# A change to a kernel

A Trainium2 kernel in raw Bass. Each change is traced through the code before it is run; then its result is given, and at the end why.

## The inputs

From the reference program:

~~~python
D_MODEL = 1024
BATCH = 1
SEQ = 256
DEPTH = 2
GRID_W = 64
CTX_LEN = 256
EPS = 1e-6
A_WIDTH = 512
A_GROUPS = 4
A_GROUP_DIM = A_WIDTH // A_GROUPS
A_CHUNK = 128
B_HEADS = 8
B_Q_LORA = 384
B_KV_LORA = 256
B_NOPE = 64
B_ROPE = 32
B_VDIM = 64
B_BLOCK = 128
ROPE_BASE = 10000.0
ROPE_FREQS = B_ROPE // 4
MLA_SCALE = (B_NOPE + B_ROPE) ** -0.5
C_HEADS = 8
C_HEAD = 64
C_WIDTH = C_HEADS * C_HEAD
C_DECAY_LORA = 64
C_AAA_LORA = 64
C_GATE_LORA = 128
C_N_DIR = 2
C_GN_EPS = 64e-5
DECAY_SCALE = 0.6065306597126334
B_COLS = B_Q_LORA + B_KV_LORA + B_ROPE
C_COLS = 3 * C_WIDTH + C_N_DIR * C_DECAY_LORA + C_N_DIR * C_AAA_LORA + C_GATE_LORA
A_COLS = 2 * A_WIDTH
G_COLS = 3 * D_MODEL
IN_COLS = B_COLS + C_COLS + A_COLS + G_COLS
Q_SL = slice(0, B_Q_LORA)
KV_SL = slice(B_Q_LORA, B_Q_LORA + B_KV_LORA)
KR_SL = slice(B_Q_LORA + B_KV_LORA, B_COLS)
C_SL = slice(B_COLS, B_COLS + C_COLS)
A_SL = slice(B_COLS + C_COLS, B_COLS + C_COLS + A_COLS)
N_EXPERTS = 16
TOP_K = 2
~~~

The reference program's inputs, by name, type and shape:

~~~text
x: float32 [1, 256, 1024]
c: float32 [1, 1024]
ctx: float32 [1, 256, 1024]
c_ctx: float32 [1024]
mod_w: float32 [2, 1024, 6144]
mod_b: float32 [2, 6144]
norm1_g: float32 [2, 1024]
norm2_g: float32 [2, 1024]
w_in: float32 [2, 1024, 6688]
a_v_gain: float32 [2, 512]
a_ws: float32 [2, 4, 128, 128]
a_bs: float32 [2, 4, 128]
b_q_norm: float32 [2, 384]
b_w_uq: float32 [2, 384, 768]
b_kv_norm: float32 [2, 256]
b_w_ukv: float32 [2, 256, 1024]
c_mu: float32 [2, 1920]
c_w0: float32 [2, 2, 512]
c_w2: float32 [2, 2, 64, 512]
c_a0: float32 [2, 2, 512]
c_a2: float32 [2, 2, 64, 512]
c_g2: float32 [2, 128, 512]
c_k_k: float32 [2, 512]
c_k_a: float32 [2, 512]
c_r_k: float32 [2, 8, 64]
c_gn_g: float32 [2, 512]
c_gn_b: float32 [2, 512]
w_up_a: float32 [2, 512, 1024]
w_up_b: float32 [2, 512, 1024]
w_up_c: float32 [2, 512, 1024]
w_o: float32 [2, 1024, 1024]
router_w: float32 [1024, 16]
router_b: float32 [16]
moe_w1: float32 [2, 16, 1024, 512]
moe_w3: float32 [2, 16, 1024, 512]
moe_w2: float32 [2, 16, 512, 1024]
final_g: float32 [1024]
~~~

## The kernel

This version passes the check below. Parts that the changes do not touch are left out, as marked.

~~~python
from contextlib import ExitStack
import numpy as np
import concourse.bass as bass
from concourse import mybir
F32 = mybir.dt.float32
ACT = mybir.ActivationFunctionType
ALU = mybir.AluOpType
AX = mybir.AxisListType
P = 128
DEPTH = 2
D = 1024
KT = D // P
CTX = 256
LAT = 256
TOK = CTX + LAT
NT = TOK // P
# ... lines 17 to 21 left out
NOPE, ROPE, VD = 64, 32, 64
QK = NOPE + ROPE
QL, KVL = 384, 256
MLA_SCALE = float((NOPE + ROPE) ** -0.5)
CW = 512
CH = 64
STEPS = TOK // CH
HS = 4
HU = 2
# ... lines 31 to 42 stand in the diff
    d, t = row // CH, row % CH
    same = d[:, None] == d[None, :]
    fwd = d[:, None] == 0
    before = np.where(fwd, t[:, None] < t[None, :], t[:, None] > t[None, :]) & same
    equal = np.eye(P, dtype=bool)
# ... lines 48 to 53 stand in the diff
    c[C_NDT] = -(before & block).astype(np.float32)
    c[C_ND] = c[C_NDT].T
    c[C_NO] = -(before & ~block).astype(np.float32).T
    for dd in range(2):
        for half in range(2):
            for i in range(CH):
                c[C_S00 + 2 * dd + half, dd * CH + i, half * CH + i] = 1.0
# ... lines 61 to 70 left out
def rope_tables():
    nf = ROPE // 4
    tok = np.arange(LAT)
    pos = np.stack([tok // 64, tok % 64], 0).astype(np.float32)
    inv = np.power(np.float32(10000.0), -np.arange(nf, dtype=np.float32) / nf)
    out = np.zeros((P, 2, LAT), np.float32)
    for ax in range(2):
        ang = pos[ax][None, :] * inv[:, None]
        for half in range(2):
            r = ax * 2 * nf + half * nf
            out[64 + r:64 + r + nf, 0] = np.cos(ang)
            out[96 + r:96 + r + nf, 1] = np.sin(ang) * (-1.0 if half == 0 else 1.0)
    return out
SHARED = {
# ... lines 85 to 103 stand in the diff
class Signals:
    def __init__(self, ctx, nc, known):
        self.ctx, self.nc, self.known = ctx, nc, known
        self.sems, self.count, self.at = {}, {}, {}
    def sem(self, name):
        name = SEMAPHORE.get(name, name)
        if name not in self.sems:
            self.sems[name] = self.ctx.enter_context(self.nc.semaphore(name))
            self.count[name] = 0
        return self.sems[name]
    def out(self, name, *key, by=1):
        s = self.sem(name)
# ... lines 116 to 119 left out
    def skip(self, name, n):
        self.sem(name)
        self.count[name] += n
    def got(self, name, *key):
        value = self.known[(name, *key)] if self.known is not None else 1
        return self.sem(name), value
# ... lines 126 to 149 left out
def build(nc, w, out, known):
    with ExitStack() as ctx:
        def sb(name, shape):
            return ctx.enter_context(nc.sbuf_tensor(name, shape, F32))
        sg = Signals(ctx, nc, known)
        OUT, GOT = sg.out, sg.got
# ... lines 156 to 159 left out
        con = sb("con", [P, NCONST, P])
        small = sb("small", [P, 150])
        vec = sb("vec", [P, NVEC])
        rep = sb("rep", [P, 4, CW])
        lora = sb("lora", [P, 3, CW])
        misc = sb("misc", [P, 2, CW])
        bias2 = misc[0:2, :, :]
        cs = misc[:, 0, :].rearrange("p (a t) -> p a t", a=2)
        bs = sb("bs", [P, 4, P])
        ws = sb("ws", [P, 4, P])
        rw = sb("rw", [P, KT, NE])
        rb = sb("rb", [P, NE])
        cc = sb("cc", [P, KT, 2])
        ca = sb("ca", [P, KT, 2])
        mod = sb("mod", [P, 48, 2])
        gain = sb("gain", [P, 2, KT, 2])
        mu2 = sb("mu2", [P, 2, 15])
        eps = sb("eps", [P, 2])
# ... lines 178 to 184 stand in the diff
        def view(at, *dims):
            n = int(np.prod(dims))
            a = arena[:, at:at + n]
            if len(dims) == 2:
# ... lines 189 to 231 left out
        at = view(4096, 4, 512)
        vsq = view(6144, 512)
        mg = view(0, KT, 512)
        sgm = view(4096, 2, 3, 512)
# ... lines 236 to 245 stand in the diff
            return CTX if l == DEPTH - 1 else 0
        def chunk_start(c, d):
            n = CTX // CH
# ... lines 249 to 251 left out
        def in_turn(make):
            flows = [make(s) for s in range(2)]
            done = False
            while not done:
                for f in flows:
# ... lines 257 to 264 stand in the diff
            sp.dma_start(x[:, :, :], w["x"]).then_inc(*OUT("x_in", by=16))
            for dst, name in ((con[:, :, :], "con"), (small[:, :], "small"), (cs[64:P, :, :], "cs"), (rw[:, :, :], "rw"),
                              (rb[:, :], "rb"), (cc[:, :, :], "cc")):
# ... lines 268 to 299 stand in the diff
        @block.tensor
        def _(pe):
            def weights(*key):
                pe.wait_ge(*GOT(f"slot{slot_of[key]}", *key))
                return ring[:, slot_of[key], :]
# ... lines 305 to 311 stand in the diff
                mm.then_inc(*OUT("norm_summed", l, which))
            def full(dst, wt, rhs, n, t0):
                for k in range(n):
                    mm = pe.matmul(dst, wt[:, k * P:(k + 1) * P], rhs[:, k, t0:TOK], start=(k == 0), stop=(k == n - 1))
                return mm
# ... lines 317 to 323 stand in the diff
                    for q in range(4):
                        wt = weights("mod", l, 4 * n + q)
                        for i in range(2):
# ... lines 327 to 329 left out
                        mm.then_inc(*OUT("chunk_used", "mod", l, 4 * n + q))
                for j in range(48):
                    if j % 4 == 0:
                        pe.wait_ge(*GOT("mod_row", l, j // 4))
# ... lines 334 to 339 stand in the diff
                    wt = weights("zc", l, i)
                    if i >= 2:
                        pe.wait_ge(*GOT("raw_copied", l, i - 2))
                    full(ps[:, i % 2, :], wt, h, KT, 0).then_inc(*OUT("chunk_used", "zc", l, i))
                for f in range(4):
# ... lines 345 to 347 left out
                    pe.matmul(ps[:, 2 + f % 2, :], C(C_BONE), kks[:, f % 2, :], start=True, stop=True) \
                        .then_inc(*OUT("kk_summed", l, f))
# ... lines 350 to 598 left out
            def gmlp(l):
# ... lines 600 to 602 left out
                for i in range(4):
                    wt = weights("zu", l, i)
                    if i >= 2:
                        pe.wait_ge(*GOT("u_gelu", l, i - 2))
                    full(ps[:, 4 + i % 2, t0:TOK], wt, h, KT, t0).then_inc(*OUT("chunk_used", "zu", l, i))
# ... lines 608 to 614 left out
                pe.wait_ge(*GOT("v_normed", l, NT - 1))
                pe.wait_ge(*GOT("u_gelu", l, 3))
                for g in range(4):
# ... lines 618 to 620 left out
                    mm.then_inc(*OUT("mixed", l, g))
            def merge(l):
                t0 = t0_of(l)
                pe.wait_ge(*GOT("ya_done", l, 3))
                pe.wait_ge(*GOT("v_normed", l, NT - 1))
                for j in range(KT):
                    for g in range(3):
                        wt = weights("gate", l, j, g)
                        if j:
                            pe.wait_ge(*GOT("gated", l, j - 1, g))
                        full(ps[:, g, t0:TOK], wt, h, KT, t0).then_inc(*OUT("chunk_used", "gate", l, j, g))
                    for g in range(3):
# ... lines 633 to 635 left out
                        if j:
                            pe.wait_ge(*GOT("merged", l, j - 1, 4))
                        for k in range(4):
                            mm = pe.matmul(ps[:, 3 + g, t0:TOK], wt[:, at_ + k * P:at_ + (k + 1) * P], y[:, 4 * g + k, t0:TOK],
                                           start=(k == 0), stop=(k == 3))
                        if g:
                            mm.then_inc(*OUT("chunk_used", "up", l, j, g // 2))
                pe.wait_ge(*GOT("merged", l, KT - 1, 4))
# ... lines 644 to 650 stand in the diff
                pe.wait_ge(*GOT("h_done", l, 1))
                for t in range(t0 // P, NT):
                    for k in range(KT):
# ... lines 654 to 693 stand in the diff
                rwkv_inputs(l)
                in_turn(lambda s: rwkv_flow(l, s))
                rwkv_readout(l)
                attention_inputs(l)
# ... lines 698 to 705 left out
        def _(act):
            def A_(o, i, f, **kw):
                return act.activation(o, i, f, **kw)
            def norm(l, which):
# ... lines 710 to 720 stand in the diff
                act.wait_ge(*GOT("norm_summed", l, which))
                act.wait_ge(*GOT("eps_set"))
                A_(rt[:, t0:], ps[:, 7, t0:], ACT.Sqrt, bias=eps[:, 0:1], scale=1.0 / D).then_inc(*OUT("norm_rooted", l, which))
                if l == DEPTH:
                    return
                for k in range(KT):
                    act.wait_ge(*GOT("x_scaled", l, which, k))
                    for s in range(t0 // CTX, 2):
                        v = h[:, k, s * CTX:(s + 1) * CTX]
                        ins = A_(v, v, ACT.Identity, scale=gain[:, which, k, s:s + 1],
                                bias=mod[:, 24 * which + k, s:s + 1])
                        ins.then_inc(*(OUT("h_done", l, which) if k == KT - 1 and s == 1 else OUT("h_part", l, which, k, s)))
            def copy(o, i):
                return A_(o, i, ACT.Copy)
            def rwkv_inputs(l):
# ... lines 736 to 743 left out
                for f in range(4):
                    act.wait_ge(*GOT("kk_clamped", l, f))
                    A_(kks[:, f % 2, :], kks[:, f % 2, :], ACT.Sqrt).then_inc(*OUT("kk_rooted", l, f))
# ... lines 747 to 751 left out
            def rwkv_step(l, c, s):
# ... lines 753 to 769 left out
                for q in range(2):
                    A_(t.tok[q], ps[:, C_, q * 256:(q + 1) * 256], ACT.Tanh, scale=0.5).then_inc(*OUT("tanhed", *k, q))
# ... lines 772 to 777 left out
                A_(t.tok[4], ps[:, D_, 0:256], ACT.Exp, scale=DECAY).then_inc(*OUT("exps", *k, 0))
                A_(t.tok[3], ps[:, D_, 256:512], ACT.Exp, scale=-DECAY).then_inc(*OUT("exps", *k, 1))
                A_(t.tok[2], ps[:, D_, 0:256], ACT.Exp, scale=-DECAY).then_inc(*OUT("exps", *k, 2))
                A_(t.end, ps[:, C_, 0:HS], ACT.Exp, scale=-DECAY).then_inc(*OUT("exps", *k, 3))
# ... lines 782 to 838 left out
            def attention_inputs(l):
# ... lines 840 to 851 left out
                for hh in range(HEADS):
                    act.wait_ge(*(GOT("q_made", l, hh) if hh % 2 == 0 else GOT("chunk_used", "uq", l, hh // 2)))
                    copy(qt[0:64, hh, t0:], ps[0:64, 4 + hh % 2, t0:]).then_inc(*OUT("q_kept", l, hh))
                for hh in range(HEADS):
                    act.wait_ge(*(GOT("k_made", l, hh) if hh < HEADS - 1 else GOT("chunk_used", "uk", l, 0)))
                    copy(kt_[0:64, hh, :], ps[0:64, 6 + hh % 2, :]).then_inc(*OUT("k_kept", l, hh))
                for i in range(NT):
                    act.wait_ge(*(GOT("v_made", l, i) if i < NT - 1 else GOT("chunk_used", "uv", l, 0)))
                    copy(vt[:, i, :], ps[:, i, :]).then_inc(*OUT("v_stored", l, i))
            def attention(l):
                pairs = attention_pairs(l)
                def probabilities(n):
# ... lines 864 to 870 left out
                    for q in range(2):
                        A_(pr[:, n % 2, q, 0:nk * P], ps[:, n % 2 * 2 + q, 0:nk * P], ACT.Exp, scale=MLA_SCALE,
                          bias=st[:, 32 + n % 2 * 8 + q:33 + n % 2 * 8 + q],
                          accum_out=st[:, 34 + n % 2 * 8 + q:35 + n % 2 * 8 + q]).then_inc(*OUT("prob", l, n, q))
                def keep(n):
# ... lines 876 to 884 left out
                    copy(y[r, 4 + hh // 2, s * CTX:(s + 1) * CTX], ps[r, 6 + n % 2, 0:256]).then_inc(*OUT("yb_kept", l, n))
# ... lines 886 to 890 left out
            def gmlp(l):
                t0 = t0_of(l)
                for i in range(4):
                    act.wait_ge(*GOT("chunk_used", "zu", l, i))
                    A_(ut[:, i, t0:], ps[:, 4 + i % 2, t0:], ACT.Gelu_apprx_tanh).then_inc(*OUT("u_gelu", l, i))
                act.wait_ge(*GOT("chunk_used", "zv", l, 3))
                for t in range(t0 // P, NT):
                    A_(vg[:, t, :], ps[:, t, :], ACT.Gelu_apprx_tanh).then_inc(*OUT("v_gelu", l, t))
                for t in range(t0 // P, NT):
                    act.wait_ge(*GOT("v_gelu", l, t))
                    if t > t0 // P:
                        act.wait_ge(*GOT("v_sq", l, t - 1))
                    A_(vsq, vg[:, t, :], ACT.Square, accum_out=st[:, 48 + t:49 + t]).then_inc(*OUT("v_sq", l, t))
                act.wait_ge(*GOT("v_sq", l, NT - 1))
                A_(st[:, 52 + t0 // P:56], st[:, 48 + t0 // P:52], ACT.Sqrt, bias=eps[:, 0:1], scale=1.0 / CW) \
                    .then_inc(*OUT("v_rooted", l))
            def merge(l):
                t0 = t0_of(l)
                for j in range(KT):
                    for g in range(3):
                        act.wait_ge(*GOT("chunk_used", "gate", l, j, g))
                        if j >= 2:
                            act.wait_ge(*GOT("merged", l, j - 2, 4))
                        elif j == 0 and g == 0:
                            act.wait_ge(*GOT("ya_done", l, 3))
# ... lines 916 to 941 stand in the diff
            act.wait_ge(*GOT("const_in"))
            A_(ca[:, :, :], cc[:, :, :], ACT.Silu).then_inc(*OUT("cond_ready"))
            for l in range(DEPTH):
# ... lines 945 to 957 left out
        def _(dve):
# ... lines 959 to 962 left out
            def norm(l, which):
                t0 = 0 if l < DEPTH and which == 0 else CTX if l == DEPTH else t0_of(l)
                V.wait_ge(*GOT("norm_rooted", l, which))
                V.reciprocal(rt[:, t0:], rt[:, t0:]).then_inc(*OUT("norm_rs", l, which))
                V.wait_ge(*GOT("norm_rs", l, which))
                for k in range(KT):
                    if l == DEPTH:
                        V.scalar_tensor_tensor(out=h[:, k, 0:LAT], in0=x[:, k, CTX:], scalar=vec[:, V_FG + k:V_FG + k + 1],
                                               in1=rt[:, t0:], op0=ALU.mult, op1=ALU.mult).then_inc(*OUT("out_ready"))
                    else:
                        TT(h[:, k, t0:], x[:, k, t0:], rt[:, t0:], ALU.mult).then_inc(*OUT("x_scaled", l, which, k))
            def modulation(l):
# ... lines 975 to 981 stand in the diff
                for q, (m, g) in enumerate(((8, V_N1), (32, V_N2))):
                    V.scalar_tensor_tensor(out=gain[:, q, :, :], in0=mod[:, m:m + 8, :], scalar=1.0,
                                           in1=vec[:, g:g + 8].unsqueeze(2).to_broadcast([P, 8, 2]),
                                           op0=ALU.add, op1=ALU.mult).then_inc(*OUT("mod_step", l, q))
                mu = vec[:, V_MU:V_MU + 15]
                V.tensor_scalar(mu2[:, 0, :], mu, 0.5, None, ALU.mult).then_inc(*OUT("mod_step", l, 2))
                V.tensor_scalar(mu2[:, 1, :], mu, -1.0, 1.0, ALU.mult, ALU.add).then_inc(*OUT("mod_ready", l))
            def rwkv_inputs(l):
                V.wait_ge(*GOT("x_scaled", l, 0, KT - 1))
                V.memset(view(MB, 1032), 0.0).then_inc(*OUT("raw_clear", l))
                V.memset(rt[:, :], 0.0).then_inc(*OUT("lora_clear", l))
# ... lines 993 to 995 left out
                for i in range(15):
# ... lines 997 to 1000 left out
                    TT(s_, r[:, :, 0:256], r[:, :, 2:258], ALU.add).then_inc(*OUT("z_sides", l, i))
# ... lines 1002 to 1011 left out
                for f in range(4):
# ... lines 1013 to 1016 left out
                    V.wait_ge(*GOT("kk_summed", l, f))
# ... lines 1018 to 1131 left out
                    V.tensor_reduce(st[:, 8:16], heads(ps[:, 0, :]), AX.X, ALU.add).then_inc(*OUT("ro", l, i, 0))
                    V.tensor_copy(st[:, 24:32], ps[:, 1, 0:8]).then_inc(*OUT("ro", l, i, 1))
                    V.wait_ge(*GOT("ro", l, i, 1))
                    V.tensor_scalar(st[:, 8:16], st[:, 8:16], 1.0 / HD, None, ALU.mult).then_inc(*OUT("ro", l, i, 2))
# ... lines 1136 to 1141 left out
                    V.tensor_reduce(st[:, 16:24], heads(tok[:, 2, :]), AX.X, ALU.add).then_inc(*OUT("var_done", l, i))
# ... lines 1143 to 1151 left out
            def attention_inputs(l):
# ... lines 1153 to 1174 left out
                for hh in range(HEADS):
                    V.wait_ge(*(GOT("q_made", l, hh) if hh % 2 == 0 else GOT("chunk_used", "uq", l, hh // 2)))
                    V.wait_ge(*(GOT("kr_made", l) if hh == 0 else GOT("q_roped", l, hh - 1)))
                    if t0 == 0:
                        V.tensor_copy(qt[64:96, hh, 0:CTX], ps[64:96, 4 + hh % 2, 0:CTX]).then_inc(*OUT("q_mid", l, hh))
                    rope(ps[:, 4 + hh % 2, :], qt[64:96, hh, CTX:], "q", l, hh).then_inc(*OUT("q_roped", l, hh))
            def attention(l):
# ... lines 1182 to 1192 left out
                for n in range(len(pairs)):
# ... lines 1194 to 1198 left out
                    V.reciprocal(st[:, c0 + 2:c0 + 4], st[:, c0 + 2:c0 + 4]).then_inc(*OUT("sum_inv", l, n))
# ... lines 1200 to 1204 left out
            def gmlp(l):
                t0 = t0_of(l)
                V.wait_ge(*GOT("v_rooted", l))
                s_ = st[:, 52 + t0 // P:56]
                V.reciprocal(s_, s_).then_inc(*OUT("v_inv", l))
                V.wait_ge(*GOT("v_inv", l))
                for t in range(t0 // P, NT):
                    V.tensor_scalar(vg[:, t, :], vg[:, t, :], st[:, 52 + t:53 + t], None, ALU.mult) \
                        .then_inc(*OUT("v_normed", l, t))
                for g in range(4):
                    V.wait_ge(*GOT("mixed", l, g))
                    o = at[:, g, t0:].rearrange("p (t i) -> p t i", i=P)
                    n = NT - t0 // P
                    V.scalar_tensor_tensor(out=o, in0=ps[:, 4 + g, t0:].rearrange("p (t i) -> p t i", i=P),
                                           scalar=vec[:, V_AVG + g:V_AVG + g + 1],
                                           in1=bs[:, g:g + 1, :].to_broadcast([P, n, P]), op0=ALU.mult, op1=ALU.add) \
                        .then_inc(*OUT("mix_biased", l, g))
                    V.wait_ge(*GOT("mix_biased", l, g))
                    TT(y[:, g, t0:], at[:, g, t0:], ut[:, g, t0:], ALU.mult).then_inc(*OUT("ya_done", l, g))
            def merge(l):
                t0 = t0_of(l)
                for j in range(KT):
                    V.wait_ge(*GOT("chunk_used", "up", l, j, 1))
                    V.wait_ge(*GOT("gated", l, j, 2))
                    o = mg[:, j, t0:]
                    for g in range(3):
                        s_ = sgm[:, j % 2, g, t0:]
                        TT(s_ if g else o, ps[:, 3 + g, t0:], s_, ALU.mult).then_inc(*OUT("merged", l, j, g))
                    for g in (1, 2):
                        V.wait_ge(*GOT("merged", l, j, g + 1))
                        TT(o, o, sgm[:, j % 2, g, t0:], ALU.add).then_inc(*OUT("merged", l, j, 2 + g))
                for j in range(KT):
                    V.wait_ge(*GOT("chunk_used", "wo", l, j))
                    for s in range(t0 // CTX, 2):
# ... lines 1239 to 1245 stand in the diff
                G = n * NG
                def grp(t):
                    return t[:, a:, :].rearrange("p t (g e) -> p (t g) e", e=EPG)
                rank = small[:, 2 + P + NE:2 + P + NE + EPG]
                dec = rank.unsqueeze(1).to_broadcast([P, G, EPG])
                m = rt[:, 0:16 * 8].rearrange("p (m g) -> p m g", g=16)
                step = [0]
                def run(ins):
                    step[0] += 1
                    ins.then_inc(*OUT("route", l, step[0]))
                    V.wait_ge(*GOT("route", l, step[0]))
                def over(i, e=EPG):
                    return m[:, i, 0:G].unsqueeze(2).to_broadcast([P, G, e])
# ... lines 1259 to 1264 left out
                V.wait_ge(*GOT("scored", l))
# ... lines 1266 to 1268 left out
                top(grp(pick), 1, grp(second))
                run(TT(m[:, 2, 0:G], m[:, 0, 0:G], m[:, 1, 0:G], ALU.add))
                def rows(i):
                    return m[:, i, 0:G].rearrange("p (t g) -> p t g", g=NG)
                dg = rank.unsqueeze(1).to_broadcast([P, n, NG])
                def wide(i):
                    return m[:, i, 0:n].unsqueeze(2).to_broadcast([P, n, NG])
                run(V.tensor_reduce(m[:, 3, 0:n], rows(2), AX.X, ALU.max))
                run(TT(rows(4), rows(2), wide(3), ALU.is_equal))
                run(TT(rows(4), rows(4), dg, ALU.mult))
# ... lines 1279 to 1319 stand in the diff
            for l in range(DEPTH):
                modulation(l)
                norm(l, 0)
# ... lines 1323 to 1334 left out
        def _(pool):
# ... lines 1336 to 1339 left out
            def run(ins, *key):
                ins.then_inc(*OUT(*key))
                last.append(key)
# ... lines 1343 to 1473 left out
~~~

## The check

Each version is built for the chip and then run in the instruction-level simulator with its race detector on. The run must end, and the outputs must be finite and agree with the reference within bounds. A version can fail by a data race, a semaphore race, a deadlock, NaN or inf, wrong values, a read of memory that it has not written, or a refusal by the build. The simulator fills memory that was never written with NaN and refuses most reads of bytes that still belong to an earlier tile.

## Change 1, to the kernel above

~~~diff
--- before.py
+++ after.py
@@ -31,12 +31,13 @@
 NE, NG, EPG, DE = 16, 4, 4, 512
 RING = 4
 SLOT = 1024
-XL = KT + NE * KT
+CAP = P
+FAR = 4096.0
 V_N1, V_N2, V_MODB, V_QN, V_KVN, V_AVG, V_MU, V_KK, V_FG = 0, 8, 16, 64, 67, 69, 73, 88, 92
 NVEC = 100
 ZR, ZK, ZV, ZKK, ZW, ZA, ZG = 0, 4, 8, 12, 16, 17, 18
-(C_ID, C_ONE, C_BONE, C_NDT, C_MS, C_MI, C_ND, C_NO, C_S00, C_S01, C_S10, C_S11) = range(12)
-NCONST = 12
+(C_ID, C_ONE, C_BONE, C_NDT, C_MS, C_MI, C_ND, C_NO, C_S00, C_S01, C_S10, C_S11, C_TRI, C_IOTA) = range(14)
+NCONST = 14
 def constants():
     c = np.zeros((NCONST, P, P), np.float32)
     row = np.arange(P)
@@ -48,6 +49,8 @@
     block = (t[:, None] // 16) == (t[None, :] // 16)
     c[C_ID] = equal
     c[C_ONE] = 1.0
+    c[C_TRI] = row[:, None] < row[None, :]
+    c[C_IOTA] = row[None, :]
     c[C_BONE] = same
     c[C_MS] = before
     c[C_MI] = before | equal
@@ -85,19 +88,19 @@
     "products_of_inverse": "p_nt2 p_n2 p_nt3 p_n4 p_nt4 p_x4 p_n8 p_x8 p_h p_ht p_x p_ht2 p_ht3 p_tt",
     "products_of_chain": "p_r p_u p_s p_o turned gram tokens_turned logits cums",
     "products_of_attention": "q_made k_made v_made scores prob_turned attended zb_summed",
-    "products_of_rest": "norm_summed kk_summed read yc_turned mixed routed comb_turned mod_turned",
+    "products_of_rest": "norm_summed kk_summed read yc_turned mixed routed mod_turned row_turned placed",
     "inverse_kept_by_act": "n2_kept n4_kept nt4_kept n8_kept h_kept x_kept ht2_kept tt_kept ar_kept bg_in",
     "chain_kept_by_act": "r_kept u_kept o_kept exps tanhed lora_in",
     "attention_by_act": "zb_kept zb_squared zb_rooted q_kept k_kept v_stored prob pt_kept yb_kept",
     "inputs_by_act": "squared norm_rooted h_done h_part raw_copied kk_rooted cond_ready zg_done mod_row",
     "readout_by_act": "var_rooted yc_kept",
-    "gmlp_by_act": "u_gelu v_gelu v_sq v_rooted scored gated",
+    "gmlp_by_act": "u_gelu v_gelu v_sq v_rooted scored gated row_kept",
     "inverse_by_dve": "nt2_kept x2_done x4_done xt_done ht_kept w_done masked bg_kept",
     "chain_by_dve": "sig_done kka kd_half kd_done bonus_a bonus_b bonus_kept operand state_sum state_new v_kept",
     "attention_by_dve": "zb_inv zb_scaled rope_sin rope_cos kr_ctx q_mid kr_made kr_spread q_roped max_raw max_done sum_inv prob_scaled",
     "inputs_by_dve": "norm_rs x_scaled mod_sum mod_step mod_ready raw_clear lora_clear state_clear z_sides z_half z_mixed kk_raw "
                      "kk_squared kk_clamped kk_inv kk_done blocks_clear eps_half eps_set out_ready",
-    "readout_by_dve": "ro var_done yc_done v_inv v_normed mix_biased ya_done merged route comb_done",
+    "readout_by_dve": "ro var_done yc_done v_inv v_normed mix_biased ya_done merged route mask_done",
     "step_by_pool": "staged ar_in x1_done x1b_done w1_done w2_done",
 }
 SEMAPHORE = {n: g for g, names in SHARED.items() for n in names.split()}
@@ -178,7 +181,7 @@
         st = sb("st", [P, 64])
         rt = sb("rt", [P, 512])
         arena = sb("arena", [P, 24640])
-        cmb = sb("cmb", [NE, TOK])
+        passes = ctx.enter_context(nc.sbuf_tensor("passes", [P, 1], mybir.dt.int32))
         ps = ctx.enter_context(nc.psum_tensor("ps", [P, 8, 512], F32))
         def C(i):
             return con[:, i, :]
@@ -236,10 +239,21 @@
         mt = view(7168, 512)
         w13 = view(0, 2, KT, 1024)
         w2 = view(16384, 2, 4, 1024)
-        he = y[:, 0:8, :].rearrange("p (u f) t -> p u f t", u=2)
-        sil = y[:, 8:10, :]
-        cb = y[:, 10:12, :]
-        cmask = rt
+        hb = h[:, :, :].rearrange("p k t -> p (k t)")
+        htok = y[:, 0:8, :].rearrange("p (n a) t -> p n (a t)", a=2)
+        xg = [hb[:, u * 1024:(u + 1) * 1024] for u in range(2)]
+        pk = [hb[:, 2048 + u * 512:2560 + u * 512].rearrange("p (n s) -> p n s", s=CAP) for u in range(2)]
+        back = [hb[:, 3072 + u * 512:3584 + u * 512] for u in range(2)]
+        het = [y[:, 8 + u, :] for u in range(2)]
+        he = [y[:, 10 + u, :] for u in range(2)]
+        ye = [rep[:, 2 * u:2 * u + 2, :] for u in range(2)]
+        pkw = lora[:, 0, :].rearrange("p (n s) -> p n s", s=CAP)
+        sil = [lora[:, 1 + u, :] for u in range(2)]
+        slots = bs[:, 0, :]
+        wsf = ws[:, :, :].rearrange("p g i -> p (g i)")
+        score, sel, pick, first, second, comb, mask, place = \
+            (wsf[:, 64 * i:64 * i + 64].rearrange("p (t e) -> p t e", e=NE) for i in range(8))
+        x_final = {}
         loads = [q for l in range(DEPTH) for q in stream(l, w)]
         slot_of = {key: i % RING for i, (key, _, _) in enumerate(loads)}
         def t0_of(l):
@@ -257,8 +271,6 @@
                     done = next(f, True) is True
         def attention_pairs(l):
             return [(s, hh) for s in (range(2) if l < DEPTH - 1 else range(1, 2)) for hh in range(HEADS)]
-        score, sel, pick, first, second, comb = \
-            (y[:, 4, 64 * i:64 * i + 64].rearrange("p (t e) -> p t e", e=NE) for i in range(6))
         block = ctx.enter_context(nc.Block())
         @block.sync
         def _(sp):
@@ -268,32 +280,36 @@
                 sp.dma_start(dst, w[name]).then_inc(*OUT("const_in", by=16))
             n = 0
             for l in range(DEPTH):
-                if l:
-                    sp.wait_ge(*GOT("h_done", l - 1, 1))
-                for dst, name in ((vec[:, :], "vec"), (rep[:, :, :], "rep"), (lora[:, :, :], "lora"),
-                                  (bias2[:, :, :], "bias2"), (bs[:, :, :], "bs"), (ws[:, :, :], "ws")):
-                    sp.dma_start(dst, w[name][l]).then_inc(*OUT("param_in", l, by=16))
                 while n < len(loads) and loads[n][0][1] == l:
                     key, src, size = loads[n]
                     if n >= RING:
                         sp.wait_ge(*GOT("chunk_used", *loads[n - RING][0]))
                     sp.dma_start(ring[:, n % RING, 0:size], src).then_inc(*OUT(f"slot{n % RING}", *key, by=16))
                     n += 1
-                sp.wait_ge(*GOT("x_added", l, KT - 1))
+                    if key == ("mod", l, 5):
+                        if l:
+                            sp.wait_ge(sg.sem(f"x_added{l - 1}"), x_final[l - 1, "sp"])
+                            sp.wait_ge(sg.sem(f"slots_moved{l - 1}"), passes_sp)
+                        for dst, name in ((vec[:, :], "vec"), (rep[:, :, :], "rep"), (lora[:, :, :], "lora"),
+                                          (bias2[:, :, :], "bias2"), (bs[:, :, :], "bs"), (ws[:, :, :], "ws")):
+                            sp.dma_start(dst, w[name][l]).then_inc(*OUT("param_in", l, by=16))
+                sp.wait_ge(*GOT(f"x_added{l}", KT - 1))
                 sp.wait_ge(*GOT("norm_summed", l, 1))
-                for u in range(2):
-                    sp.dma_start(w13[:, u, :, :], w["w13"][l, u]).then_inc(*OUT(f"w13_in{u}", l, by=16))
-                    sp.dma_start(w2[:, u, :, :], w["w2"][l, u]).then_inc(*OUT(f"w2_in{u}", l, by=16))
-                later13 = w["w13"][l].rearrange("(i u) p k n -> i u p k n", u=2)[1:]
-                later2 = w["w2"][l].rearrange("(i u) p k n -> i u p k n", u=2)[1:]
-                with sp.Fori(0, NE // 2 - 1, 1) as i:
+                sp.wait_ge(*GOT("passes_set", l))
+                passes_sp = sp.value_load(passes[0:1, 0:1], min_val=1, max_val=TOK // CAP)
+                x_final[l, "sp"] = passes_sp * (NE * KT) + KT
+                pairs13 = w["w13"][l].rearrange("(i u) p k n -> i u p k n", u=2)
+                pairs2 = w["w2"][l].rearrange("(i u) p k n -> i u p k n", u=2)
+                with sp.Fori(0, passes_sp, 1) as p:
+                    sp.wait_ge(sg.sem(f"x_added{l}"), p * (NE * KT) + KT)
                     for u in range(2):
-                        sp.wait_ge(sg.sem("y_done"), i * 16 + (l * NE * 8 + 8 * u + 8))
-                        sp.dma_start(w13[:, u, :, :], later13[i, u]).then_inc(sg.sem(f"w13_in{u}"), 16)
-                        sp.dma_start(w2[:, u, :, :], later2[i, u]).then_inc(sg.sem(f"w2_in{u}"), 16)
-                for u in range(2):
-                    sg.skip(f"w13_in{u}", 16 * (NE // 2 - 1))
-                    sg.skip(f"w2_in{u}", 16 * (NE // 2 - 1))
+                        sp.dma_start(w13[:, u, :, :], pairs13[0, u]).then_inc(sg.sem(f"w13_in{u}{l}"), 16)
+                        sp.dma_start(w2[:, u, :, :], pairs2[0, u]).then_inc(sg.sem(f"w2_in{u}{l}"), 16)
+                    with sp.Fori(0, NE // 2 - 1, 1) as i:
+                        for u in range(2):
+                            sp.wait_ge(sg.sem(f"y_done{l}"), p * NE + i * 2 + (u + 1))
+                            sp.dma_start(w13[:, u, :, :], pairs13[1:][i, u]).then_inc(sg.sem(f"w13_in{u}{l}"), 16)
+                            sp.dma_start(w2[:, u, :, :], pairs2[1:][i, u]).then_inc(sg.sem(f"w2_in{u}{l}"), 16)
             sp.wait_ge(*GOT("out_ready",))
             sp.dma_start(out, h[:, :, 0:LAT]).then_inc(*OUT("out_stored", by=16))
             sp.wait_ge(*GOT("out_stored"))
@@ -305,7 +321,7 @@
             def norm(l, which):
                 t0 = 0 if l < DEPTH and which == 0 else CTX if l == DEPTH else t0_of(l)
                 if which == 1:
-                    pe.wait_ge(*GOT("x_added", l, KT - 1))
+                    pe.wait_ge(*GOT(f"x_added{l}", KT - 1))
                 for k in range(KT):
                     pe.wait_ge(*GOT("squared", l, which, k))
                     mm = pe.matmul(ps[:, 7, t0:], C(C_ONE), sq[:, k, t0:], start=(k == 0), stop=(k == KT - 1))
@@ -317,7 +333,6 @@
             def modulation(l):
                 pe.wait_ge(*GOT("cond_ready"))
                 pe.wait_ge(*GOT("const_in"))
-                pe.wait_ge(*GOT("param_in", l))
                 for n in range(12):
                     if n >= 2:
                         pe.wait_ge(*GOT("mod_row", l, n - 2))
@@ -334,6 +349,7 @@
                     mm = pe.transpose(ps[:, 0, 2 * j:2 * j + 2], y[0:2, j // 4, j % 4 * P:(j % 4 + 1) * P], con[0:2, C_ID, 0:2])
                 mm.then_inc(*OUT("mod_turned", l))
             def rwkv_inputs(l):
+                pe.wait_ge(*GOT("param_in", l))
                 pe.wait_ge(*GOT("h_done", l, 0))
                 pe.wait_ge(*GOT("mod_ready", l))
                 for i in range(15):
@@ -644,7 +660,7 @@
                 for j in range(KT):
                     wt = weights("wo", l, j)
                     if j >= 2:
-                        pe.wait_ge(*GOT("x_added", l, j - 2))
+                        pe.wait_ge(*GOT(f"x_added{l}", j - 2))
                     full(ps[:, 6 + j % 2, t0:TOK], wt, mg, KT, t0).then_inc(*OUT("chunk_used", "wo", l, j))
             def router(l):
                 t0 = t0_of(l)
@@ -654,40 +670,79 @@
                         mm = pe.matmul(ps[:, 6, t * NE:(t + 1) * NE], h[:, k, t * P:(t + 1) * P], rw[:, k, :],
                                        start=(k == 0), stop=(k == KT - 1))
                 mm.then_inc(*OUT("routed", l))
-                pe.wait_ge(*GOT("comb_done", l))
                 for t in range(t0 // P, NT):
-                    mm = pe.transpose(ps[0:NE, 7, t * P:(t + 1) * P], comb[:, t, :], C(C_ID))
-                mm.then_inc(*OUT("comb_turned", l))
+                    if t >= t0 // P + 2:
+                        pe.wait_ge(*GOT("row_kept", l, t - 2))
+                    for f in range(KT):
+                        b = t % 2 * 2 + f // 4
+                        mm = pe.transpose(ps[:, b, f % 4 * P:(f % 4 + 1) * P], h[:, f, t * P:(t + 1) * P], C(C_ID))
+                    mm.then_inc(*OUT("row_turned", l, t))
+                pe.wait_ge(*GOT("mask_done", l))
+                a = t0 // P
+                for t in range(a, NT):
+                    for i in range(a, t + 1):
+                        pe.matmul(ps[:, 6, 64 + t * NE:64 + (t + 1) * NE], C(C_ONE if i < t else C_TRI), mask[:, i, :],
+                                  start=(i == a), stop=(i == t))
+                for i in range(a, NT):
+                    mm = pe.matmul(ps[:, 6, 128:128 + NE], C(C_ONE), mask[:, i, :], start=(i == a), stop=(i == NT - 1))
+                mm.then_inc(*OUT("placed", l))
             def experts(l):
                 t0 = t0_of(l)
-                nf = l * NE * 4
-                nd = l * NE * 8
-                ne = l * NE
-                pe.wait_ge(*GOT("comb_spread", l, "first"))
-                with pe.Fori(0, NE, 2) as e:
-                    for u in range(2):
-                        pe.wait_ge(sg.sem(f"w13_in{u}"), e * 8 + 16 * (l * (NE // 2) + 1))
-                        for f in range(4):
-                            if f == 1:
-                                pe.wait_ge(sg.sem("comb_masked"), e + (ne + u + 1))
-                                pe.wait_ge(sg.sem("comb_spread"), e + (ne + u + l + 1))
-                                pe.matmul(ps[:, 7, t0:TOK], con[0:NE, C_ONE, :], cmask[0:NE, t0:TOK], start=True,
-                                          stop=True).then_inc(sg.sem("comb_rowed"), 1)
-                            pe.wait_ge(sg.sem("he_gated"), e * 4 + (nf + 4 * (l + 1) + 4 * u + f - 1))
+                tiles = range(t0 // P, NT)
+                def S(name):
+                    return sg.sem(f"{name}{l}")
+                pe.wait_ge(*GOT("passes_set", l))
+                pe.wait_ge(*GOT("row_kept", l, NT - 1))
+                n_passes = pe.value_load(passes[0:1, 0:1], min_val=1, max_val=TOK // CAP)
+                with pe.Fori(0, n_passes, 1) as p:
+                    with pe.Fori(0, NE // 2, 1) as j:
+                        n = pe.snap(p * NE + j * 2)
+                        for u in range(2):
+                            pe.wait_ge(S("picks"), n + (u + 1))
+                            pe.wait_ge(S("xg_kept"), n + u)
+                            for f in range(KT):
+                                for t in tiles:
+                                    mm = pe.matmul(ps[:, f // 4, f % 4 * P:(f % 4 + 1) * P], htok[:, t, f * P:(f + 1) * P],
+                                                   pk[u][:, t, :], start=(t == tiles[0]), stop=(t == NT - 1))
+                            mm.then_inc(S("gathered"), 1)
+                            pe.wait_ge(S("weighted"), n + (u + 1))
+                            pe.wait_ge(S("back_kept"), n + u)
+                            for t in tiles:
+                                mm = pe.transpose(ps[:, 7, t * P:(t + 1) * P], pkw[:, t, :], C(C_ID))
+                            mm.then_inc(S("turned_back"), 1)
+                        for u in range(2):
+                            pe.wait_ge(S("xg_kept"), n + (u + 1))
+                            pe.wait_ge(S(f"w13_in{u}"), p * (8 * NE) + j * 16 + 16)
+                            pe.wait_ge(S("he_done"), n + u)
+                            pe.wait_ge(S("ye_kept"), n)
                             for q in range(2):
                                 for k in range(KT):
-                                    mm = pe.matmul(ps[:, 2 * q + f % 2, t0:TOK],
-                                                   w13[:, u, k, q * 512 + f * P:q * 512 + (f + 1) * P], h[:, k, t0:TOK],
-                                                   start=(k == 0), stop=(k == KT - 1))
-                            mm.then_inc(sg.sem("h13_done"), 1)
-                        pe.wait_ge(sg.sem(f"w2_in{u}"), e * 8 + 16 * (l * (NE // 2) + 1))
-                        pe.wait_ge(sg.sem("he_done"), e * 4 + (nf + 4 * u + 4))
-                        for d in range(KT):
-                            pe.wait_ge(sg.sem("x_added"), e * 8 + (XL * l + 8 * u + 7 + d))
+                                    mm = pe.matmul(ps[:, 3 + q, :], xg[u][:, k * P:(k + 1) * P],
+                                                   w13[:, u, k, q * 512:(q + 1) * 512], start=(k == 0), stop=(k == KT - 1))
+                            mm.then_inc(S("h13_done"), 1)
+                        for u in range(2):
+                            pe.wait_ge(S("he_done"), n + (u + 1))
+                            pe.wait_ge(S("het_kept"), n + u)
                             for k in range(4):
-                                mm = pe.matmul(ps[:, 4 + d % 2, t0:TOK], w2[:, u, k, d * P:(d + 1) * P], he[:, u, k, t0:TOK],
-                                               start=(k == 0), stop=(k == 3))
-                            mm.then_inc(sg.sem("y_done"), 1)
+                                mm = pe.transpose(ps[:, 2, k * P:(k + 1) * P], he[u][:, k * P:(k + 1) * P], C(C_ID))
+                            mm.then_inc(S("he_turned"), 1)
+                            pe.wait_ge(S("het_kept"), n + (u + 1))
+                            pe.wait_ge(S(f"w2_in{u}"), p * (8 * NE) + j * 16 + 16)
+                            if u == 0:
+                                pe.wait_ge(S("x_added"), n * KT + KT)
+                            for q in range(2):
+                                for k in range(4):
+                                    mm = pe.matmul(ps[:, (5, 3)[u] + q, :], het[u][:, k * P:(k + 1) * P],
+                                                   w2[:, u, k, q * 512:(q + 1) * 512], start=(k == 0), stop=(k == 3))
+                            mm.then_inc(S("y_done"), 1)
+                        for u in range(2):
+                            pe.wait_ge(S("ye_kept"), n + (u + 1))
+                            pe.wait_ge(S("back_kept"), n + (u + 1))
+                            for d in range(KT):
+                                if u or d >= 2:
+                                    pe.wait_ge(S("x_added"), n * KT + (KT + KT * u + d - 1))
+                                pe.matmul(ps[:, 5 + d % 2, t0:TOK], ye[u][:, d // 4, d % 4 * P:(d % 4 + 1) * P],
+                                          back[u][:, t0:TOK], start=True, stop=True).then_inc(S("scattered"), 1)
             for l in range(DEPTH):
                 modulation(l)
                 norm(l, 0)
@@ -710,11 +765,11 @@
                 t0 = 0 if l < DEPTH and which == 0 else CTX if l == DEPTH else t0_of(l)
                 for k in range(KT):
                     if which == 1:
-                        act.wait_ge(*GOT("x_added", l, k))
+                        act.wait_ge(*GOT(f"x_added{l}", k))
                         if k == 0:
                             act.wait_ge(*GOT("chunk_used", "wo", l, KT - 1))
                     elif l:
-                        act.wait_ge(sg.sem("x_added"), XL * l)
+                        act.wait_ge(sg.sem(f"x_added{l - 1}"), x_final[l - 1, "act"])
                     else:
                         act.wait_ge(*GOT("x_in"))
                     A_(sq[:, k, t0:], x[:, k, t0:], ACT.Square).then_inc(*OUT("squared", l, which, k))
@@ -916,26 +971,39 @@
                         A_(sgm[:, j % 2, g, t0:], ps[:, g, t0:], ACT.Sigmoid).then_inc(*OUT("gated", l, j, g))
             def experts(l):
                 t0 = t0_of(l)
+                def S(name):
+                    return sg.sem(f"{name}{l}")
                 act.wait_ge(*GOT("routed", l))
                 A_(score[:, t0 // P:, :], ps[:, 6, t0 // P * NE:NT * NE].rearrange("p (t e) -> p t e", e=NE), ACT.Sigmoid) \
                     .then_inc(*OUT("scored", l))
-                act.wait_ge(*GOT("comb_turned", l))
-                copy(cmb[0:NE, t0:], ps[0:NE, 7, t0:]).then_inc(*OUT("comb_spread", l, "first"))
-                sg.skip("comb_spread", NE)
-                nf, ne = l * NE * 4, l * NE
-                with act.Fori(0, NE, 2) as e:
-                    for u in range(2):
-                        for f in range(4):
-                            if f == 1:
-                                act.wait_ge(sg.sem("comb_rowed"), e + (ne + u + 1))
-                                act.wait_ge(sg.sem("he_gated"), e * 4 + (nf + 4 * (l + 1) + 4 * u - 3))
-                                copy(cb[:, u, t0:], ps[:, 7, t0:]).then_inc(sg.sem("comb_spread"), 1)
-                            act.wait_ge(sg.sem("h13_done"), e * 4 + (nf + 4 * u + f + 1))
-                            act.wait_ge(sg.sem("he_gated"), e * 4 + (nf + 4 * (l + 1) + 4 * u + f - 1))
-                            A_(sil[:, f % 2, t0:], ps[:, f % 2, t0:], ACT.Silu).then_inc(sg.sem("silu_done"), 1)
+                for t in range(t0 // P, NT):
+                    act.wait_ge(*GOT("row_turned", l, t))
+                    b = t % 2 * 2
+                    copy(htok[:, t, :].rearrange("p (b k) -> p b k", b=2), ps[:, b:b + 2, :]).then_inc(*OUT("row_kept", l, t))
+                act.wait_ge(*GOT("passes_set", l))
+                n_passes = act.value_load(passes[0:1, 0:1], min_val=1, max_val=TOK // CAP)
+                x_final[l, "act"] = n_passes * (NE * KT) + KT
+                with act.Fori(0, n_passes, 1) as p:
+                    with act.Fori(0, NE // 2, 1) as j:
+                        n = act.snap(p * NE + j * 2)
+                        act.wait_ge(S("scattered"), n * KT)
+                        for u in range(2):
+                            act.wait_ge(S("gathered"), n + (u + 1))
+                            copy(xg[u].rearrange("p (b k) -> p b k", b=2), ps[:, 0:2, :]).then_inc(S("xg_kept"), 1)
+                            act.wait_ge(S("turned_back"), n + (u + 1))
+                            copy(back[u][:, t0:], ps[:, 7, t0:]).then_inc(S("back_kept"), 1)
+                        for u in range(2):
+                            act.wait_ge(S("h13_done"), n + (u + 1))
+                            A_(sil[u], ps[:, 3, :], ACT.Silu).then_inc(S("silu_done"), 1)
+                        for u in range(2):
+                            act.wait_ge(S("he_turned"), n + (u + 1))
+                            copy(het[u], ps[:, 2, :]).then_inc(S("het_kept"), 1)
+                            act.wait_ge(S("y_done"), n + (u + 1))
+                            b = (5, 3)[u]
+                            copy(ye[u], ps[:, b:b + 2, :]).then_inc(S("ye_kept"), 1)
             def modulation(l):
                 if l:
-                    act.wait_ge(sg.sem("x_added"), XL * l)
+                    act.wait_ge(sg.sem(f"x_added{l - 1}"), x_final[l - 1, "act"])
                 for n in range(12):
                     act.wait_ge(*GOT("chunk_used", "mod", l, 4 * n + 3))
                     copy(y[0:2, n, :], ps[0:2, 1 + n % 2, :]).then_inc(*OUT("mod_row", l, n))
@@ -975,7 +1043,7 @@
                 V.wait_ge(*GOT("param_in", l))
                 V.wait_ge(*GOT("mod_turned", l))
                 if l:
-                    V.wait_ge(sg.sem("x_added"), XL * l)
+                    V.wait_ge(sg.sem(f"x_added{l - 1}"), x_final[l - 1, "dve"])
                 TT(mod[:, :, :], ps[:, 0, 0:96].rearrange("p (j s) -> p j s", s=2),
                    vec[:, V_MODB:V_MODB + 48].unsqueeze(2).to_broadcast([P, 48, 2]), ALU.add).then_inc(*OUT("mod_sum", l))
                 V.wait_ge(*GOT("mod_sum", l))
@@ -1239,7 +1307,7 @@
                         r = slice(s * CTX, (s + 1) * CTX)
                         ins = V.scalar_tensor_tensor(out=x[:, j, r], in0=ps[:, 6 + j % 2, r], scalar=mod[:, 16 + j, s:s + 1],
                                                      in1=x[:, j, r], op0=ALU.mult, op1=ALU.add)
-                    ins.then_inc(*OUT("x_added", l, j))
+                    ins.then_inc(*OUT(f"x_added{l}", j))
             def router(l):
                 a = t0_of(l) // P
                 n = NT - a
@@ -1279,41 +1347,61 @@
                 run(V.tensor_reduce(m[:, 3, 0:n], rows(4), AX.X, ALU.max))
                 run(TT(rows(4), rows(4), wide(3), ALU.is_equal))
                 run(TT(grp(first), grp(first), grp(second), ALU.add))
-                run(TT(grp(first), grp(first), over(4), ALU.mult))
-                run(TT(first[:, a:, :], first[:, a:, :], score[:, a:, :], ALU.mult))
+                TT(grp(mask), grp(first), over(4), ALU.mult).then_inc(*OUT("mask_done", l))
+                V.wait_ge(*GOT("mask_done", l))
+                run(TT(first[:, a:, :], mask[:, a:, :], score[:, a:, :], ALU.mult))
                 run(V.tensor_reduce(m[:, 5, 0:n], first[:, a:, :], AX.X, ALU.add))
                 run(V.reciprocal(m[:, 5, 0:n], m[:, 5, 0:n]))
-                TT(comb[:, a:, :], first[:, a:, :], m[:, 5, 0:n].unsqueeze(2).to_broadcast([P, n, NE]), ALU.mult) \
-                    .then_inc(*OUT("comb_done", l))
+                run(TT(comb[:, a:, :], first[:, a:, :], m[:, 5, 0:n].unsqueeze(2).to_broadcast([P, n, NE]), ALU.mult))
+                V.wait_ge(*GOT("placed", l))
+                pos = ps[:, 6, 64 + a * NE:64 + NT * NE].rearrange("p (t e) -> p t e", e=NE)
+                run(V.scalar_tensor_tensor(out=place[:, a:, :], in0=pos, scalar=-FAR, in1=mask[:, a:, :], op0=ALU.add, op1=ALU.mult))
+                run(V.tensor_scalar(place[:, a:, :], place[:, a:, :], FAR, None, ALU.add))
+                run(V.tensor_reduce(m[:, 6, 0:1], ps[:, 6, 128:128 + NE], AX.X, ALU.max))
+                run(V.tensor_scalar(m[:, 6, 1:2], m[:, 6, 0:1], float(CAP), 1.0, ALU.is_gt, ALU.add))
+                for i in range(2, TOK // CAP):
+                    run(V.tensor_scalar(m[:, 6, 2:3], m[:, 6, 0:1], float(i * CAP), None, ALU.is_gt))
+                    run(TT(m[:, 6, 1:2], m[:, 6, 1:2], m[:, 6, 2:3], ALU.add))
+                run(V.tensor_copy(slots, C(C_IOTA)))
+                V.tensor_copy(passes[:, :], m[:, 6, 1:2]).then_inc(*OUT("passes_set", l))
             def experts(l):
                 t0 = t0_of(l)
-                nf, nd, ne = l * NE * 4, l * NE * 8, l * NE
-                V.wait_ge(*GOT("comb_spread", l, "first"))
-                for i in range(4):
-                    V.memset(st[:, 60:61], 0.0).then_inc(sg.sem("he_gated"), 1)
-                    V.wait_ge(sg.sem("he_gated"), nf + 4 * l + i + 1)
-                with V.Fori(0, NE, 2) as e:
-                    for u in range(2):
-                        V.wait_ge(sg.sem("comb_rowed"), e + (ne + u))
-                        V.tensor_scalar(cmask[0:NE, t0:], cmb[:, t0:], small[0:NE, bass.ds(e + (2 + P + u), 1)], None, ALU.mult) \
-                            .then_inc(sg.sem("comb_masked"), 1)
-                        for f in range(4):
-                            V.wait_ge(sg.sem("silu_done"), e * 4 + (nf + 4 * u + f + 1))
-                            TT(he[:, u, f, t0:], ps[:, 2 + f % 2, t0:], sil[:, f % 2, t0:], ALU.mult) \
-                                .then_inc(sg.sem("he_gated"), 1)
-                            V.wait_ge(sg.sem("he_gated"), e * 4 + (nf + 4 * (l + 1) + 4 * u + f + 1))
-                            V.wait_ge(sg.sem("comb_spread"), e + (ne + u + l + 2))
-                            TT(he[:, u, f, t0:], he[:, u, f, t0:], cb[:, u, t0:], ALU.mult).then_inc(sg.sem("he_done"), 1)
-                        for d in range(KT):
-                            V.wait_ge(sg.sem("y_done"), e * 8 + (nd + 8 * u + d + 1))
-                            V.wait_ge(sg.sem("x_added"), e * 8 + (XL * l + 8 * u + d + 1))
-                            for s in range(t0 // CTX, 2):
-                                r = slice(s * CTX, (s + 1) * CTX)
-                                ins = V.scalar_tensor_tensor(out=x[:, d, r], in0=ps[:, 4 + d % 2, r],
-                                                             scalar=mod[:, 40 + d, s:s + 1], in1=x[:, d, r],
-                                                             op0=ALU.mult, op1=ALU.add)
-                            ins.then_inc(sg.sem("x_added"), 1)
-                sg.skip("x_added", NE * KT)
+                a = t0 // P
+                nt = NT - a
+                def S(name):
+                    return sg.sem(f"{name}{l}")
+                V.wait_ge(*GOT("passes_set", l))
+                V.wait_ge(*GOT("row_turned", l, NT - 1))
+                n_passes = V.value_load(passes[0:1, 0:1], min_val=1, max_val=TOK // CAP)
+                x_final[l, "dve"] = n_passes * (NE * KT) + KT
+                sl = slots.unsqueeze(1).to_broadcast([P, nt, CAP])
+                with V.Fori(0, n_passes, 1) as p:
+                    with V.Fori(0, NE // 2, 1) as j:
+                        n = V.snap(p * NE + j * 2)
+                        for u in range(2):
+                            def of_expert(t):
+                                e = wsf[:, (5 if t == "comb" else 7) * 64 + a * NE:][:, 0:nt * NE]
+                                return e.rearrange("p (t e) -> p t e", e=NE)[:, :, bass.ds(j * 2 + u, 1)].to_broadcast([P, nt, CAP])
+                            V.wait_ge(S("slots_moved"), p)
+                            TT(pk[u][:, a:, :], sl, of_expert("place"), ALU.is_equal).then_inc(S("picks"), 1)
+                            V.wait_ge(S("picks"), n + (u + 1))
+                            V.wait_ge(S("turned_back"), n + u)
+                            TT(pkw[:, a:, :], pk[u][:, a:, :], of_expert("comb"), ALU.mult).then_inc(S("weighted"), 1)
+                        for u in range(2):
+                            V.wait_ge(S("silu_done"), n + (u + 1))
+                            TT(he[u], ps[:, 4, :], sil[u], ALU.mult).then_inc(S("he_done"), 1)
+                        for u in range(2):
+                            for d in range(KT):
+                                V.wait_ge(S("scattered"), n * KT + (KT * u + d + 1))
+                                V.wait_ge(S("x_added"), n * KT + (KT * u + d + 1))
+                                for s in range(t0 // CTX, 2):
+                                    r = slice(s * CTX, (s + 1) * CTX)
+                                    ins = V.scalar_tensor_tensor(out=x[:, d, r], in0=ps[:, 5 + d % 2, r],
+                                                                 scalar=mod[:, 40 + d, s:s + 1], in1=x[:, d, r],
+                                                                 op0=ALU.mult, op1=ALU.add)
+                                ins.then_inc(S("x_added"), 1)
+                    V.wait_ge(S("weighted"), p * NE + NE)
+                    V.tensor_scalar(slots, slots, float(CAP), None, ALU.add).then_inc(S("slots_moved"), 1)
             V.memset(eps[:, 0:1], EPS).then_inc(*OUT("eps_half"))
             V.memset(eps[:, 1:2], GN_EPS).then_inc(*OUT("eps_set"))
             V.wait_ge(*GOT("const_in"))
~~~

### Trace

1. Hunks in order.
 - Constants: `XL` goes; `CAP`=128 and `FAR`=4096 come; `con` gets C_TRI and C_IOTA.
 - Signal groups renamed.
 - `cmb` dropped, int32 `passes` [P,1] added.
 - New views over `h`, `y`, `rep`, `lora`, `bs`, `ws`; the router scratch moves from y[:,4] to `ws`.
 - SP: parameter DMAs move behind chunk ("mod", l, 5); expert loads gain an outer pass loop.
 - PE: `param_in` wait moves to `rwkv_inputs`; router adds transposes and counts; experts become gather, h13, transpose, w2, scatter.
 - ACT and DVE: matching loops; `x_added` becomes one semaphore per layer.

2. Space. `con` grows 2·128·4 = 1024 bytes per partition, `passes` adds a few, and `cmb` releases 2048. The total falls.

3. Views. `h` holds 8·512 = 4096: xg 0..2047, pk 2048..3071, back 3072..4095. `y`: htok rows 0..7, het 8..9, he 10..11. `ws` holds 512 = 8·64, so comb is index 5 and place index 7, as `of_expert` has it. `lora`: pkw row 0, sil rows 1..2. `rep`: ye[0] rows 0..1, ye[1] rows 2..3. None overlap.

4. Is anything in those buffers still wanted? ACT writes score into ws after `routed`, which PE issues after the gmlp matmuls; the Trainium skill's TensorE page says matmuls complete in program order. `slots` covers bs, whose last reader was `mix_biased` on DVE, waited for. htok overwrites y after `row_turned`, behind merge's reads. pk overwrites h only after `row_turned`, NT-1, the last read of h; xg follows `gathered`. Each has an ordered predecessor.

5. Router values. C_TRI[k,m]=1 for k<m, so as lhsT it yields the exclusive count; earlier tiles add C_ONE. `(pos-4096)*mask+4096` is exact: pos when chosen, 4096 otherwise. The columns at 64 are written for t in a..3, and the read `64 + a*NE:64 + NT*NE` matches. Columns 128..143 hold totals. Passes = 1+(max>128), plus (>256) and (>384), giving 1..4. Does a later start in bank 6 spoil an earlier count? It clears bits only, and each group is finished before the next opens. Score in columns 0..63 was already read, since `mask_done` follows `scored`.

6. Transposes: t=0 uses banks 0,1; t=1 banks 2,3; t=2 waits `row_kept` 0. For l=1, t=2 and 3 take banks 0,1 and 2,3. Merge's readers of banks 0..5 are done through `merged` KT-1,4, which follows the gated sigmoids. The last reader of banks 0..3 here is `row_kept` NT-1, awaited before the first gather.

7. Expert shapes. Gather gives [feature, slot]; xg slice k is [128 features, 128 slots]; h13 gives [slot,512] in banks 3 and 4; he transposes into bank 2; w2 gives [slot,1024]; scatter lhsT is ye [slot, feature] with back [slot, token]. An empty slot gives zeros through Silu·product. Tokens outside a pass match no slot. For l=1 only tiles 2,3 enter, and pk, pkw and back are written there.

8. First pair, n=0. DVE: picks 1, weighted 1, then waits `turned_back`≥1 before pkw for u=1. PE: gather 0, turn 0, `xg_kept`≥1, gather 1, `back_kept`≥1, turn 1. ACT serves gathered 1, turned 1, gathered 2, turned 2. h13 u=0 needs xg_kept 1 and w13 16; u=1 needs he_done 1. DVE reaches he after both picks. he_turned 1, het_kept 1, y into banks 5,6, ye_kept 1; u=1 likewise into banks 3,4 after he_done 2. ACT's order he_turned, y_done, he_turned, y_done agrees. No cycle appears.

9. Scatter. `x_added` begins at 8. u=0,d=0,1 write banks 5,6 after ye_kept 1. d=2 waits 9, so d=0's read is over. u=1,d=0 waits 8+8-1=15: seven additions done, d=6 last used bank 5. u=1,d=1 waits 16, freeing bank 6. Next pair, n=2: w2 u=0 waits 2·8+8=24, which is all 16 additions. DVE's own `n*KT+(KT*u+d+1)` for u=1,d=0 is 9: the addition to x[:,0] by expert 0. At the last pair, n=14: last addition brings 136 = 128+8, equal to `x_final` for one pass.

10. Reuse across pairs. ACT waits `scattered` n·8 before rewriting xg, back, sil, het, ye, and every reader lies before those scatters. pk is rewritten after DVE has waited the last scatter. pkw at the next u=0 waits `turned_back` n. Bank 3 for the next h13 waits `ye_kept` n, both copies of the old pair included.

11. Weight loads. Per pass and u: one plus seven loads, 128 = 8·NE. PE at p=1,j=0 waits 144, right. Inner i=0,u=1 waits y_done 2; i=6,u=1 waits 14, expert 13, whose buffer gets expert 15. Pass p≥1 starts after x_added p·128+8. Do two DMAs share a semaphore in flight? Each reload needs y_done, which PE reaches only after the full earlier count, so the DMA page's caution is met.

12. Passes. `passes_set` precedes all four value loads. The second layer's write follows work that all four engines fed after reading. `slots` moves after weighted p·16+16; the next pass waits `slots_moved` p; SP waits for the full count before loading bs.

13. Moved parameters. SP issues mod chunks 0..5, with chunks 4 and 5 needing only chunks 0 and 1 used. PE modulation needs no parameter in its printed lines (327-329 are left out), and DVE's own `param_in` wait precedes V_MODB. So SP at l=1 can wait x_added0 without blocking the experts. That count also covers readers of rep, lora and ws. PE waits `param_in` before lora use. cs lies in partitions 64 up, clear of bias2.

14. Layer turn. PE may write mod results into banks 1 and 2 while DVE ends scatter reads of 5,6: separate banks. Bank 0,1 copies and bank 2 copies were waited. ACT writes y rows only after `x_final`. ACT's and DVE's key exists when modulation(1) is traced, set by experts(0) on the same engine; norm(DEPTH) uses l-1=1, also set.

15. Operands: no GpSimd on PSUM, PSUM writes fp32, each matmul at most 512 columns in one bank. `TT(he)` has one PSUM input; the x update has one. The dynamic slice is j*2+u ≤ 15.

16. Forecast: no fault found. The riskiest access is y for u=1 landing in banks 3,4 while SiLU and product have just read them; `he_done` n+2 closes it, since the product needs SiLU's result. Residual risk sits in unprinted lines and register expressions kept past loops.

Verdict before the run: it passes the check (chance of passing: 83 in 100).

### Result

The version passed the check.

## Why change 1 passed

A near version failed with a data race:

~~~text
RaceCondition: Single-core race (core 0)
WRITE(bs) without proper synchronization with prior op WRITE(bs) which is DVE instruction #1255, but this WRITE is only synchronized with DVE instructions through #1254. The current op is SDMA packets on HWDGE queue of SP (qSPDynamicHW) engines 0,1,2,3,4,5,6,7,8,9,10,11,12,13,14,15 (#186 on engine 0).
[cut]
~~~

From that version to this one:

~~~diff
--- before.py
+++ after.py
@@ -290,4 +290,5 @@
                         if l:
                             sp.wait_ge(sg.sem(f"x_added{l - 1}"), x_final[l - 1, "sp"])
+                            sp.wait_ge(sg.sem(f"slots_moved{l - 1}"), passes_sp)
                         for dst, name in ((vec[:, :], "vec"), (rep[:, :, :], "rep"), (lora[:, :, :], "lora"),
                                           (bias2[:, :, :], "bias2"), (bs[:, :, :], "bs"), (ws[:, :, :], "ws")):
~~~

The tightest place is the reuse of `bs`. `slots = bs[:, 0, :]` holds the slot numbers, and DVE ends every pass with `V.tensor_scalar(slots, slots, float(CAP), None, ALU.add)`, which raises `slots_moved`. That write comes after the pass's last `x_added` increment. So SP's wait on `x_final[l - 1, "sp"]`, which is passes·128 + 8, covers every x update but not the last move of the slots.

In the near version only that wait stood before the layer 1 parameter DMAs. The message pairs an SDMA WRITE(bs) with DVE #1255, while SP is synchronized only through #1254. Likely #1255 is the final slots addition and #1254 the final x update.

The added line `sp.wait_ge(sg.sem(f"slots_moved{l - 1}"), passes_sp)` closes it. The count starts at 0 and gains one per pass, so it equals `passes_sp` only after the last move. `passes_sp` still holds layer 0's value there, because layer 1 loads it later in program order.

The rule comes from the message and the code: a DMA issued by one engine may overwrite a buffer that another engine wrote only after a wait that covers the last compute write. For `rep`, `lora` and `ws` the older wait suffices in the printed lines, since their expert uses precede the last x update.

The trace in hindsight. The forecast was right. Step 12 decided it: "SP waits for the full count before loading bs". That is the line the near version lacked, though the step does not say that `x_added0` alone leaves the last slots write uncovered. Step 13 rightly limits that count to "rep, lora and ws". Recounting 24, 136, 144 and `y_done` 14 agrees with the code. One phrase is inexact: step 1 says "Signal groups renamed", but the group names stay and only their members change (`comb_turned` and `comb_done` go; `row_turned`, `placed`, `row_kept` and `mask_done` come). Step 16 names banks 3 and 4 as riskiest; that place is closed by `he_done` n+2, but the near fault lay in `bs`. Steps 4, 13 and 15 rest partly on left-out readers of `ws`, `rep`, `lora` and on Pool code. The pass settles, for the simulator, the doubt about register expressions kept past loops; the chip was not run.

To carry over. When a change keeps loop state in a buffer that a later DMA reloads, find the engine's very last write to it, after the loop's other signals, and check that the DMA's wait counts that write.
